# A change to a kernel

A Trainium2 kernel in Tile for eight cores. Each change is traced through the code before it is run; then its result is given, and at the end why.

## The inputs

From the reference program:

~~~python
D_MODEL = 1024
BATCH = 1
SEQ = 512
DEPTH = 1
PLE_DIM = 256
D_POOL = 512
POOL_WINDOWS = (2, 4, 8, 16)
N_POOL_GROUPS = len(POOL_WINDOWS)
POOL_GROUP = D_POOL // N_POOL_GROUPS
D_ATTN = D_MODEL - D_POOL
N_HEADS = 8
HEAD_DIM = D_ATTN // N_HEADS
MOBA_BLOCK = 256
MOBA_TOPK = 3
Q_CHUNK = 32
NUM_BUCKETS = 32
MAX_DISTANCE = 128
D_FF = 2816
CONV_WIDTH = 3
EPS = 1e-6
D_IN = D_POOL + 3 * D_ATTN
kernel_name = "hybrid_pool_moba_convffn_block"
_drawn_inputs = setup_float32
def setup_float32(seed: int = 0) -> dict:
    key = jax.random.key(0)
    ks = jax.random.split(key, 20)
    f32 = jnp.float32
    nrm = lambda k, shape, s: jax.random.normal(k, shape, f32) * s
    gain = lambda k: 1.0 + nrm(k, (DEPTH, D_MODEL), 0.05)
    return {
        "x": nrm(ks[0], (BATCH, SEQ, D_MODEL), 1.0),
        "p": nrm(ks[1], (DEPTH, BATCH, SEQ, PLE_DIM), 1.0),
        "rel_bias": nrm(ks[2], (NUM_BUCKETS, N_HEADS), 0.5),
        "g_mix_pre": gain(ks[3]),
        "g_mix_post": gain(ks[4]),
        "g_ffn_pre": gain(ks[5]),
        "g_ffn_post": gain(ks[6]),
        "w_in": nrm(ks[7], (DEPTH, D_MODEL, D_IN), D_MODEL ** -0.5),
        "w_pool": nrm(ks[8], (DEPTH, N_POOL_GROUPS, POOL_GROUP, POOL_GROUP), POOL_GROUP ** -0.5),
        "pool_scale": 1.0 + nrm(ks[9], (DEPTH, D_POOL), 0.1),
        "w_out": nrm(ks[10], (DEPTH, D_MODEL, D_MODEL), D_MODEL ** -0.5),
        "w_up": nrm(ks[11], (DEPTH, D_MODEL, 2 * D_FF), D_MODEL ** -0.5),
        "conv_w": nrm(ks[12], (DEPTH, CONV_WIDTH, D_FF), CONV_WIDTH ** -0.5),
        "conv_b": nrm(ks[13], (DEPTH, D_FF), 0.02),
        "w_down": nrm(ks[14], (DEPTH, D_FF, D_MODEL), D_FF ** -0.5),
        "w_ple": nrm(ks[15], (DEPTH, PLE_DIM, D_MODEL), PLE_DIM ** -0.5),
        "w_ple_gate": nrm(ks[16], (DEPTH, D_MODEL, D_MODEL), D_MODEL ** -0.5),
    }
def setup_float32(seed=0):
    import zlib
    import numpy as np
    out = dict(_drawn_inputs(seed))
    spreads = {}
    factors = {'conv_b': 5.198}
    for name, (base, spread) in spreads.items():
        noise = np.random.default_rng([zlib.crc32(name.encode()), seed]).standard_normal(out[name].shape)
        drawn = base * np.exp(spread * noise) if base else spread * noise
        out[name] = __import__('jax').numpy.asarray(drawn.astype(out[name].dtype))
    for name, factor in factors.items():
        out[name] = (out[name] * factor).astype(out[name].dtype)
    return out
def setup_inputs():
    return {k: jnp.asarray(v).astype(jnp.bfloat16) for k, v in setup_float32(0).items()}
~~~

## The kernel

This version passes the check below.

~~~python
import numpy as np
import ml_dtypes
import concourse.bass as bass
from concourse import mybir
BF = mybir.dt.bfloat16
F32 = mybir.dt.float32
AF = mybir.ActivationFunctionType
ALU = mybir.AluOpType
AX = mybir.AxisListType
RG = [list(range(8))]
EPS = 1e-6
NEG = -1.0e30
def input_shard_spec():
    C = ("core_a", "core_b", "hbm")
    return {
        "rel_bias": (None, C),
        "conv_w": (None, None, C),
        "conv_b": (None, C),
        "w_down": (None, C, None),
    }
def _bucket(d):
    n = np.maximum(d, 0)
    nf = np.maximum(n, 1).astype(np.float32)
    large = 16 + (np.log(nf / np.float32(16)) / np.float32(np.log(8.0)) * np.float32(16)).astype(np.int32)
    large = np.minimum(large, 31)
    return np.where(n < 16, n, large)
def _consts():
    c = np.zeros((128, 1152), np.float32)
    c[:, 0:128] = np.eye(128)
    c[:, 128:256] = np.eye(128)[::-1]
    d = 511 - np.arange(639)
    for e in range(639):
        if d[e] >= 0:
            c[_bucket(d[e : e + 1])[0], 384 + e] = 1.0
        else:
            c[32, 384 + e] = 1.0
    c[0, 1024:1088] = 1.0
    c[1, 1088:1152] = 1.0
    bands = np.zeros((4, 128, 272), np.float32)
    s = np.arange(128)[:, None]
    t = np.arange(128)[None, :]
    for g, w in enumerate((2, 4, 8, 16)):
        inw = (t >= s) & (t - s < w)
        bands[g, :, 0:128] = inw / np.minimum(t + 1, w) - (t == s)
        bands[g, :, 128:256] = inw / w - (t == s)
        t2 = np.arange(16)[None, :] + 128
        bands[g, :, 256:272] = ((t2 >= s) & (t2 - s < w)) / w
    pair = np.zeros((128, 128), np.float32)
    for p in range(128):
        pair[p, p] = pair[p, (p + 64) % 128] = 1.0 / 1024
    b = ml_dtypes.bfloat16
    return c[:, 0:256].astype(b), c[0:33, 384:1152].astype(b), bands.astype(b), pair
def kernel(tc, ins, outs):
    nc = tc.nc
    out = outs[0]
    x = ins["x"][0]
    eye_np, sel_np, bands_np, pair_np = _consts()
    eye_d = nc.inline_tensor(eye_np, name="eye_c")
    sel_d = nc.inline_tensor(sel_np, name="sel_c")
    band_d = nc.inline_tensor(bands_np, name="band_c")
    pair_d = nc.inline_tensor(pair_np, name="pair_c")
    KT = ((0, 128), (128, 128), (256, 96))
    mm = nc.tensor.matmul
    with (
        tc.sbuf_pool(name="sb", bufs=1) as pool,
        tc.sbuf_pool(name="wk", bufs=3) as wk,
        tc.psum_pool(name="ps", bufs=7) as pp,
        tc.psum_pool(name="pd", bufs=1) as pdm,
        tc.manual_schedule(),
    ):
        def ps(shape=(128, 512), dt=F32):
            return pp.tile(list(shape), dt, tag="bank", name="bank")
        def sb(shape, dt, name):
            return pool.tile(list(shape), dt, name=name)
        def after(later, earlier):
            tc.add_manual_dep(
                later.ins, earlier.ins.name,
                mybir.DependencyInfo(mybir.DependencyClass.Sync, mybir.DependencyReason.DATA),
                reason="load order",
            )
        plr = sb([128, 4, 64], BF, "plr")
        atr = sb([128, 4, 64], BF, "atr")
        hg = [sb([128, 8, 128], BF, f"hg{c}") for c in range(4)]
        CH = [(128 * b, 128) for b in range(4)]
        yr = [sb([128, 8, w], BF, f"yr{z}") for z, (_, w) in enumerate(CH)]
        allf = [sb([128, 8, 256], BF, f"allf{q}") for q in range(2)]
        shared = [t[:] for t in (plr, atr, *hg, *yr, *allf)]
        dm = pdm.tile([128, 512], F32, name="dm")
        zz = sb([128, 640], BF, "zz")
        def keep_busy(n):
            for _ in range(n):
                mm(dm[:], lhsT=zz[:, 512:640], rhs=zz[:, 0:512], start=True, stop=True)
        ld = nc.sync.dma_start
        ldg = nc.gpsimd.dma_start
        xT = [sb([128, 8, 128], BF, f"xT{i}") for i in range(4)]
        sq = [sb([128, 8, 128], BF, f"sq{i}") for i in range(4)]
        eye = sb([128, 256], BF, "eye")
        xload = [
            nc.sync.dma_start_transpose(out=xT[i][:], in_=x[128 * i : 128 * i + 128, :]) for i in range(4)
        ]
        after(xload[2], xload[0])
        ident = eye[:, 0:128]
        exch = eye[:, 128:256]
        rbx = sb([33, 1], BF, "rbx")
        sel = sb([33, 768], BF, "sel")
        gpre8 = sb([8, 128], BF, "gpre8")
        nc.vector.memset(rbx[32:33, :], NEG)
        nc.scalar.dma_start(out=eye[:], in_=eye_d[:, :])
        nc.scalar.dma_start(out=gpre8[:], in_=ins["g_mix_pre"][0].rearrange("(k p) -> k p", p=128))
        nc.scalar.dma_start(out=rbx[0:32, :], in_=ins["rel_bias"][:, :])
        nc.scalar.dma_start(out=sel[:], in_=sel_d[:, :])
        epst = sb([128, 1], F32, "epst")
        nc.vector.memset(epst[:], EPS)
        warm0 = sb([1, 1], F32, "warm0")
        nc.scalar.activation(warm0[:], epst[0:1, :], AF.Abs_reciprocal_sqrt)
        win = sb([128, 8, 4, 64], BF, "win")
        wv = ins["w_in"][0].rearrange("(k p) (s c) -> s p k c", p=128, s=4)
        SLOT = (3, 0, 1, 2)
        pidg = nc.gpsimd.partition_id()
        for s in (1, 2, 3, 0):
            dma = ldg(out=win[:, :, SLOT[s], :], in_=wv[s, :, :, bass.ds(pidg * 64, 64)])
            if s == 3:
                after(dma, xload[1])
        nc.vector.memset(zz[:], 0.0)
        mhalf = sb([128, 1], F32, "mhalf")
        nc.vector.memset(mhalf[:], -0.5)
        ones = sb([128, 128], BF, "ones")
        nc.vector.memset(ones[:], 1.0 / 1024)
        ones32 = sb([128, 128], F32, "ones32")
        nc.vector.memset(ones32[:], 1.0)
        st = sb([128, 8], F32, "st")
        nc.vector.memset(st[:, 7:8], 0.0)
        wpz = sb([128, 4, 4, 128], BF, "wpz")
        nc.vector.memset(wpz[:], 0.0)
        psc4 = sb([4, 128], BF, "psc4")
        cw4 = sb([4, 352], BF, "cw4")
        pairm = sb([128, 128], F32, "pairm")
        ldg(out=psc4[:], in_=ins["pool_scale"][0].rearrange("(g d) -> g d", d=128))
        ldg(out=cw4[0:3, :], in_=ins["conv_w"][0])
        ldg(out=cw4[3:4, :], in_=ins["conv_b"][:, :])
        ldg(out=pairm[:], in_=pair_d[:, :])
        wg = sb([128, 8, 4, 64], BF, "wg")
        gpre = sb([128, 8], BF, "gpre")
        def fold(s, eng=nc.vector):
            g3 = gpre[:].unsqueeze(2).to_broadcast([128, 8, 64])
            if s == 1:
                eng.scalar_tensor_tensor(
                    out=wg[:, :, 0, :], in0=win[:, :, 0, :], scalar=0.125, in1=g3, op0=ALU.mult, op1=ALU.mult
                )
            else:
                eng.tensor_tensor(wg[:, :, SLOT[s], :], win[:, :, SLOT[s], :], g3, op=ALU.mult)
        def square(i):
            nc.vector.tensor_tensor(sq[i][:], xT[i][:], xT[i][:], op=ALU.mult)
        keep_busy(6)
        square(0)
        pw_ = ps()
        pw2 = ps()
        pt = ps()
        wvec = sb([1, 640], BF, "wvec")
        Tb = sb([128, 512], BF, "Tb")
        mm(pt[:, 0:8], lhsT=gpre8[:], rhs=ident[0:8, 0:8], start=True, stop=True)
        nc.vector.tensor_copy(gpre[:], pt[:, 0:8])
        keep_busy(1)
        def bias_tile():
            mm(pw_[0:1, 0:320], lhsT=rbx[:], rhs=sel[:, 0:320], start=True, stop=True)
            mm(pw2[0:1, 0:320], lhsT=rbx[:], rhs=sel[:, 320:640], start=True, stop=True)
            nc.scalar.copy(wvec[:, 0:320], pw_[0:1, 0:320])
            wv_done = nc.scalar.copy(wvec[:, 320:640], pw2[0:1, 0:320])
            wv_ap = wvec[:]
            nc.scalar.dma_start(
                out=Tb[:], in_=bass.AP(tensor=wv_ap.tensor, offset=wv_ap.offset, ap=[wv_ap.ap[0], [1, 128], [1, 512]])
            )
            return wv_done
        fold(0, nc.gpsimd)
        pid = nc.sync.partition_id()
        band = sb([128, 272], BF, "band")
        ld(out=band[:], in_=band_d[bass.ds(pid // 2, 1), :, :].rearrange("o s c -> (o s) c"))
        psc = sb([128, 4], F32, "psc")
        cvw = sb([128, 3, 4], F32, "cvw")
        def columns():
            mm(dm[:, 12:16], lhsT=psc4[:], rhs=ident[0:4, 0:4], start=True, stop=True)
            for kt, (o, n) in enumerate(KT):
                mm(dm[0:n, 4 * kt : 4 * kt + 4], lhsT=cw4[:, o : o + n], rhs=ident[0:4, 0:4], start=True, stop=True)
            nc.vector.tensor_copy(psc[:], dm[:, 12:16])
            nc.vector.tensor_copy(cvw[:, 0:2, :], dm[:, 0:8].rearrange("p (k c) -> p k c", k=2))
            nc.vector.tensor_copy(cvw[0:96, 2, :], dm[0:96, 8:12])
        ps_qk = [ps(), ps()]
        A = [ps() for _ in range(4)]
        qT = sb([64, 512], BF, "qT")
        kT = sb([64, 512], BF, "kT")
        vu = sb([128, 4, 128], BF, "vu")
        rcb = sb([128, 4, 129], F32, "rcb")
        OT = sb([64, 8, 64], BF, "OT")
        plT = sb([64, 8, 64], BF, "plT")
        ssum = sb([128, 4], F32, "ssum")
        nmax = sb([128, 4], F32, "nmax")
        rinv = sb([128, 4], F32, "rinv")
        def mean_sq(i):
            for k in range(8):
                mm(A[i][:, 0:128], lhsT=ones[:], rhs=sq[i][:, k, :], start=(k == 0), stop=(k == 7))
            for k in range(8):
                mm(A[i][:, 128:129], lhsT=sq[i][:, k, :], rhs=ones[:, 0:1], start=(k == 0), stop=(k == 7))
        def ms_scale(i):
            nc.scalar.activation(rcb[:, i, :], A[i][:, 0:129], AF.Abs_reciprocal_sqrt, bias=epst[:])
        def project_qk(i):
            ts = slice(128 * (i % 2), 128 * (i % 2) + 128)
            for k in range(8):
                mm(
                    ps_qk[i // 2][:, ts], lhsT=wg[:, k, 0:2, :].rearrange("p s c -> p (s c)"), rhs=xT[i][:, k, :],
                    start=(k == 0), stop=(k == 7),
                )
        def evac_qk(z):
            for dst, p0 in ((kT, 64), (qT, 0)):
                nc.vector.tensor_tensor(
                    dst[:, 256 * z : 256 * z + 256].rearrange("p (i t) -> p i t", i=2),
                    ps_qk[z][p0 : p0 + 64, 0:256].rearrange("p (i t) -> p i t", i=2),
                    rcb[p0 : p0 + 64, 2 * z : 2 * z + 2, 0:128], op=ALU.mult,
                )
        def project_vu(i):
            for k in range(8):
                mm(
                    ps_vu[i // 2][:, i % 2, :], lhsT=xT[i][:, k, :],
                    rhs=wg[:, k, 2:4, :].rearrange("p s (a f) -> p s f a", f=4), start=(k == 0), stop=(k == 7),
                )
        def evac_vu(z):
            nc.vector.tensor_tensor(
                vu[:, 2 * z : 2 * z + 2, :], ps_vu[z][:],
                rcb[:, 2 * z : 2 * z + 2, 128:129].to_broadcast([128, 2, 128]), op=ALU.mult,
            )
        def pooling(i):
            c0 = 128 * (i % 2)
            mm(
                ps_pl[i // 2][0:64, c0 : c0 + 128], lhsT=vu[:, i, 64:128],
                rhs=band[:, 0:128] if i == 0 else band[:, 128:256], start=True, stop=(i == 0),
            )
            if i:
                mm(
                    ps_pl[i // 2][0:64, c0 : c0 + 16], lhsT=vu[:, i - 1, 64:128], rhs=band[:, 256:272],
                    start=False, stop=True,
                )
        S, P, PT = {}, {}, {}
        def scores(i):
            c0, n = 128 * i, 128 * i + 128
            S[i] = ps()
            mm(S[i][:, 0:n], lhsT=exch, rhs=Tb[:, 512 - n : 512], start=True, stop=False)
            mm(S[i][:, 0:n], lhsT=qT[:, c0:n], rhs=kT[:, 0:n], start=False, stop=True)
        def rowmax(i):
            n = 128 * i + 128
            nc.vector.tensor_reduce(out=nmax[:, i : i + 1], in_=S[i][:, 0:n], op=ALU.max, axis=AX.X, negate=True)
        dgi = [sb([128, 128], BF, f"dgi{i}") for i in range(4)]
        def softmax(i):
            n = 128 * i + 128
            P[i] = sb([128, 512], BF, f"P{i}")
            nc.scalar.activation(
                P[i][:, 0:n], S[i][:, 0:n], AF.Exp, bias=nmax[:, i : i + 1], accum_out=ssum[:, i : i + 1]
            )
        def rsum(i):
            nc.vector.reciprocal(rinv[:, i : i + 1], ssum[:, i : i + 1])
        def norm(i):
            nc.vector.tensor_scalar(
                out=dgi[i][:], in0=ident, scalar1=rinv[:, i : i + 1], scalar2=None, op0=ALU.mult
            )
        def flip_p(i):
            ptp = ps([128, 4, 128])
            for j in range(i + 1):
                mm(ptp[:, j, :], lhsT=P[i][:, 128 * j : 128 * j + 128], rhs=dgi[i][:], start=True, stop=True)
            return ptp
        def evac_p(i, ptp, eng):
            PT[i] = sb([128, 4, 128], BF, f"PT{i}")
            eng(PT[i][:, 0 : i + 1, :], ptp[:, 0 : i + 1, :])
        def values(i):
            ps_o = ps()
            for j in range(i + 1):
                mm(ps_o[0:64, 0:128], lhsT=vu[:, j, 0:64], rhs=PT[i][:, j, :], start=(j == 0), stop=(j == i))
            return (nc.scalar.copy if i % 2 == 0 else nc.vector.tensor_copy)(
                OT[:, :, 16 * i : 16 * i + 16], ps_o[0:64, 0:128].rearrange("p (j s) -> p s j", s=8)
            )
        mean_sq(0)
        nc.scalar.activation(sq[1][:], xT[1][:], AF.Square)
        ms_scale(0)
        fold(1)
        mean_sq(1)
        ms_scale(1)
        fold(2)
        wv_done = bias_tile()
        wo_p = sb([128, 4, 1024], BF, "wo_p")
        wo_a = sb([128, 4, 1024], BF, "wo_a")
        wov = ins["w_out"][0]
        woav = wov[512:1024].rearrange("(p f) n -> p f n", f=4)
        xo = sb([128, 512], BF, "xo")
        xov = x.rearrange("(j s) (h f) -> h j s f", s=8, h=2)
        gb = {}
        for g in range(4):
            dma = ld(
                out=wpz[32 * g : 32 * g + 32, :, g, :], in_=ins["w_pool"][0, g].rearrange("(p f) d -> p f d", f=4)
            )
            if g == 0:
                after(dma, wv_done)
            ld(out=wo_p[:, g, :], in_=wov[128 * g : 128 * g + 128, :])
        for h in range(2):
            ld(out=xo[64 * h : 64 * h + 64, :], in_=xov[h, :, bass.ds(pid, 1), :].rearrange("j s f -> (j s) f"))
        po = sb([64, 256], BF, "po")
        pov = ins["p"][0, 0].rearrange("(j s) c -> j s c", s=8)
        def load_gain(nm):
            gb[nm] = sb([128, 512], BF, nm + "_b")
            for h in range(2):
                ld(
                    out=gb[nm][64 * h : 64 * h + 64, :],
                    in_=ins[nm][0:1, 512 * h : 512 * h + 512].to_broadcast([64, 512]),
                )
        for f in range(3):
            ld(out=wo_a[:, f, :], in_=woav[:, f, :])
        load_gain("g_mix_post")
        load_gain("g_ffn_pre")
        project_qk(0)
        project_qk(1)
        square(2)
        mean_sq(2)
        ms_scale(2)
        square(3)
        project_qk(2)
        mean_sq(3)
        ms_scale(3)
        nc.scalar.activation(warm0[:], epst[0:1, :], AF.Exp)
        evac_qk(0)
        fold(3)
        project_qk(3)
        evac_qk(1)
        columns()
        ps_vu = [ps([128, 2, 128])]
        project_vu(0)
        scores(3)
        rowmax(3)
        scores(2)
        rowmax(2)
        project_vu(1)
        evac_vu(0)
        ps_vu.append(ps([128, 2, 128]))
        project_vu(2)
        scores(1)
        rowmax(1)
        project_vu(3)
        scores(0)
        with tc.collective(replica_groups=RG, shared_outs=shared, sems=13) as cc:
            sems = list(cc.sems)
            def exchange(dst, src, **word):
                sem = sems.pop(0)
                inc = cc.remote_dma_broadcast_einops(dst, src, remote_sem=sem, **word)
                cc.wait_inc(sem, inc, acquire=[dst])
            for i in (3, 2, 1):
                softmax(i)
            rsum(3)
            evac_vu(1)
            rowmax(0)
            ps_pl = [ps(), ps()]
            def evac_pl(z):
                return nc.scalar.copy(
                    plT[:, :, 32 * z : 32 * z + 32].rearrange("p s j -> p j s"),
                    ps_pl[z][0:64, 0:256].rearrange("p (j s) -> p j s", s=8),
                )
            pooling(0)
            pooling(1)
            evac_pl(0)
            softmax(0)
            norm(3)
            rsum(2)
            rsum(1)
            norm(2)
            rsum(0)
            norm(1)
            norm(0)
            keep_busy(1)
            pooling(2)
            pooling(3)
            pl_done = evac_pl(1)
            exchange(plr[:], plT[:], rearrange="R (f a) S t -> S (R a) f t", sizes={"a": 16})
            after(ld(out=wo_a[:, 3, :], in_=woav[:, 3, :]), pl_done)
            ld(out=po[:], in_=pov[:, bass.ds(pid, 1), :].rearrange("j s c -> (j s) c"))
            tp3 = flip_p(3)
            evac_p(3, tp3, nc.scalar.copy)
            tp2 = flip_p(2)
            evac_p(2, tp2, nc.vector.tensor_copy)
            tp1 = flip_p(1)
            evac_p(1, tp1, nc.scalar.copy)
            tp0 = flip_p(0)
            evac_p(0, tp0, nc.vector.tensor_copy)
            keep_busy(1)
            jk = [wk.tile([128, 512], F32, name="junk") for _ in range(2)]
            first_o = values(3)
            values(2)
            values(1)
            last_o = values(0)
            nc.scalar.activation(jk[0][:], xo[:], AF.Square, accum_out=st[:, 6:7])
            nc.scalar.activation(warm0[:], ssum[0:1, 0:1], AF.Abs_reciprocal_sqrt)
            mxT = sb([128, 4, 64], BF, "mxT")
            for z in range(2):
                gs = slice(2 * z, 2 * z + 2)
                ps_mx = ps([128, 2, 64])
                for g in (2 * z, 2 * z + 1):
                    for f in range(4):
                        mm(ps_mx[:, g % 2, :], lhsT=wpz[:, f, g, :], rhs=plr[:, f, :], start=(f == 0), stop=(f == 3))
                nc.vector.tensor_tensor(
                    mxT[:, gs, :], ps_mx[:], psc[:, gs].unsqueeze(2).to_broadcast([128, 2, 64]), op=ALU.mult
                )
            exchange(atr[:], OT[:], rearrange="R (f a) S t -> S (R a) f t", sizes={"a": 16})
            ps_y = [ps(), ps()]
            def proj_out(cb, kts):
                for kt in kts:
                    src = mxT if kt < 4 else atr
                    w = wo_p if kt < 4 else wo_a
                    for h in range(2):
                        c0 = 512 * h + 256 * cb
                        mm(
                            ps_y[cb][64 * h : 64 * h + 64, 0:256], lhsT=src[:, kt % 4, :],
                            rhs=w[:, kt % 4, c0 : c0 + 256], start=(kt == 0), stop=(kt == 7),
                        )
            pxx = sb([128, 128], F32, "pxx")
            nc.vector.tensor_scalar(out=pxx[:], in0=pairm[:], scalar1=st[:, 6:7], scalar2=None, op0=ALU.mult)
            xog = sb([128, 512], F32, "xog")
            nc.vector.scalar_tensor_tensor(
                out=xog[:], in0=xo[:], scalar=2.0, in1=gb["g_mix_post"][:], op0=ALU.mult, op1=ALU.mult
            )
            xg2 = sb([128, 512], BF, "xg2")
            nc.vector.tensor_tensor(xg2[:], xo[:], gb["g_ffn_pre"][:], op=ALU.mult)
            keep_busy(1)
            proj_out(0, range(8))
            proj_out(1, range(8))
            wup = sb([128, 8, 704], BF, "wup")
            wuv = ins["w_up"][0].rearrange("(h k p) (s c) -> k s p h c", h=2, p=128, s=2)
            KORD = [(c, h) for c in range(4) for h in range(2)]
            wu2 = wup[:].rearrange("p (h k) n -> k p h n", h=2)
            dma = ld(out=wu2[0, :, :, 0:352], in_=wuv[0, 0, :, :, bass.ds(pid * 352, 352)])
            after(dma, first_o)
            dma = ldg(out=wu2[0, :, :, 384:704], in_=wuv[0, 1, :, :, bass.ds(pidg * 352, 320)])
            after(dma, last_o)
            for c in range(1, 4):
                ld(out=wu2[c, :, :, 0:352], in_=wuv[c, 0, :, :, bass.ds(pid * 352, 352)])
                ldg(out=wu2[c, :, :, 384:704], in_=wuv[c, 1, :, :, bass.ds(pidg * 352, 320)])
            ld(
                out=wup[:, :, 352:384],
                in_=ins["w_up"][0].rearrange("(k p) (s c) -> s p k c", p=128, s=2)[1, :, :, bass.ds(pid * 352 + 320, 32)],
            )
            wple = sb([128, 2, 1024], BF, "wple")
            for k in range(2):
                ld(out=wple[:, k, :], in_=ins["w_ple"][0, 128 * k : 128 * k + 128, :])
            yg = sb([128, 512], F32, "yg")
            ygg = sb([128, 512], BF, "ygg")
            r = sb([128, 3], F32, "r")
            cs = [slice(0, 256), slice(256, 512)]
            ptp = ps([128, 2, 64], BF)
            for k in range(2):
                nc.tensor.transpose(ptp[:, k, :], po[:, 128 * k : 128 * k + 128], ident[0:64, 0:64])
            pT = sb([128, 2, 64], BF, "pT")
            pra, prb = ps(), ps()
            for cb in range(2):
                nc.vector.tensor_tensor(yg[:, cs[cb]], ps_y[cb][:, 0:256], gb["g_mix_post"][:, cs[cb]], op=ALU.mult)
                nc.scalar.activation(jk[0][:, cs[cb]], ps_y[cb][:, 0:256], AF.Square, accum_out=st[:, cb : cb + 1])
                mm(pra[:, 0:1], lhsT=pairm[:], rhs=st[:, cb : cb + 1], start=(cb == 0), stop=(cb == 1))
                if cb == 0:
                    mm(prb[:, 0:128], lhsT=ones32[:], rhs=pxx[:], start=True, stop=False)
                    keep_busy(1)
                nc.vector.scalar_tensor_tensor(
                    out=jk[1][:, cs[cb]], in0=yg[:, cs[cb]], scalar=1.0, in1=xog[:, cs[cb]], op0=ALU.mult,
                    op1=ALU.mult, accum_out=st[:, 2 + cb : 3 + cb],
                )
                if cb == 0:
                    nc.scalar.activation(jk[0][:, cs[cb]], yg[:, cs[cb]], AF.Square, accum_out=st[:, 4:5])
                    nc.scalar.copy(pT[:], ptp[:])
                else:
                    nc.vector.scalar_tensor_tensor(
                        out=jk[1][:, cs[cb]], in0=yg[:, cs[cb]], scalar=1.0, in1=yg[:, cs[cb]], op0=ALU.mult,
                        op1=ALU.mult, accum_out=st[:, 5:6],
                    )
                nc.gpsimd.tensor_tensor(ygg[:, cs[cb]], yg[:, cs[cb]], gb["g_ffn_pre"][:, cs[cb]], op=ALU.mult)
            nc.scalar.activation(r[:, 0:1], pra[:, 0:1], AF.Abs_reciprocal_sqrt, bias=epst[:])
            keep_busy(3)
            bc = sb([128, 2], F32, "bc")
            bs = sb([128, 1], F32, "bs")
            nc.vector.scalar_tensor_tensor(
                out=bc[:], in0=st[:, 4:6], scalar=r[:, 0:1], in1=st[:, 2:4], op0=ALU.mult, op1=ALU.add,
                accum_out=bs[:],
            )
            pss = sb([128, 128], F32, "pss")
            nc.vector.tensor_scalar(
                out=pss[:], in0=pairm[:], scalar1=bs[:], scalar2=r[:, 0:1], op0=ALU.mult, op1=ALU.mult
            )
            mm(prb[:, 0:128], lhsT=ones32[:], rhs=pss[:], start=False, stop=True)
            rb = sb([128, 128], F32, "rb")
            nc.scalar.activation(rb[:], prb[:, 0:128], AF.Abs_reciprocal_sqrt, bias=epst[:])
            keep_busy(1)
            xh = sb([128, 512], BF, "xh")
            pth = [ps([128, 2, 128], BF) for _ in range(2)]
            for cb in range(2):
                nc.vector.scalar_tensor_tensor(
                    out=xh[:, cs[cb]], in0=ygg[:, cs[cb]], scalar=r[:, 0:1], in1=xg2[:, cs[cb]], op0=ALU.mult,
                    op1=ALU.add,
                )
                for c in (2 * cb, 2 * cb + 1):
                    nc.tensor.transpose(pth[cb][:, c % 2, :], xh[:, 128 * c : 128 * c + 128], ident)
            keep_busy(1)
            for c in range(4):
                hT = sb([128, 128], BF, f"hT{c}")
                ht_done = nc.vector.tensor_tensor(hT[:], pth[c // 2][:, c % 2, :], rb[:], op=ALU.mult)
                exchange(hg[c][:], hT[:], repeat="R P F -> S P R F")
            keep_busy(2)
            nc.scalar.activation(warm0[:], epst[0:1, :], AF.Gelu_apprx_tanh)
            x1 = sb([128, 512], F32, "x1")
            nc.vector.scalar_tensor_tensor(
                out=x1[:], in0=yg[:], scalar=r[:, 0:1], in1=xo[:], op0=ALU.mult, op1=ALU.add
            )
            x1b = sb([128, 512], BF, "x1b")
            nc.vector.tensor_copy(x1b[:], x1[:])
            ps_p = ps()
            for k in range(2):
                for h in range(2):
                    mm(
                        ps_p[64 * h : 64 * h + 64, :], lhsT=pT[:, k, :], rhs=wple[:, k, 512 * h : 512 * h + 512],
                        start=(k == 0), stop=(k == 1),
                    )
            pwh = sb([128, 512], F32, "pwh")
            nc.scalar.activation(pwh[:], ps_p[:], AF.Copy, scale=0.5)
            act = {}
            GV = {}
            COL = {(0, 0): 0, (1, 0): 128, (2, 0): 256, (0, 1): 384, (1, 1): 512, (2, 1): 640}
            def up(kt, s, zs):
                o = COL[kt, s]
                if (kt, s) not in GV:
                    GV[kt, s] = ps()
                for z in zs:
                    c, h = KORD[z]
                    if (kt, s) == (2, 1):
                        for th in range(2):
                            m = mm(
                                GV[kt, s][64 * th : 64 * th + 64, 0:256].rearrange("p (r j) -> p r j", r=4),
                                lhsT=wup[:, 4 * h + c, o : o + 64],
                                rhs=hg[c][:, 4 * th : 4 * th + 4, 64 * h : 64 * h + 64],
                                start=(z == 0), stop=(z == 7),
                            )
                        continue
                    m = mm(
                        GV[kt, s][:].rearrange("p (r j) -> p r j", r=8), lhsT=wup[:, 4 * h + c, o : o + 128],
                        rhs=hg[c][:, :, 64 * h : 64 * h + 64], start=(z == 0), stop=(z == 7),
                    )
                return m
            def conv(kt):
                o, n = KT[kt]
                G = GV[kt, 0]
                cv = wk.tile([128, 512], F32, name="cv")
                nc.scalar.activation(
                    cv[0:n, :], G[0:n, :], AF.Identity, bias=cvw[0:n, kt, 3:4], scale=cvw[0:n, kt, 2:3]
                )
                c3 = cv[:].rearrange("p (r j) -> p r j", r=8)
                g3 = G[:].rearrange("p (r j) -> p r j", r=8)
                for tap, d in ((1, 1), (0, 2)):
                    w = cvw[0:n, kt, tap : tap + 1]
                    nc.vector.scalar_tensor_tensor(
                        out=cv[0:n, 64 * d : 512], in0=G[0:n, 0 : 512 - 64 * d], scalar=w,
                        in1=cv[0:n, 64 * d : 512], op0=ALU.mult, op1=ALU.add,
                    )
                    nc.vector.scalar_tensor_tensor(
                        out=c3[0:n, 0:d, 1:64], in0=g3[0:n, 8 - d : 8, 0:63], scalar=w, in1=c3[0:n, 0:d, 1:64],
                        op0=ALU.mult, op1=ALU.add,
                    )
                return cv
            def gelu(kt, cv):
                n = KT[kt][1]
                ge = wk.tile([128, 512], F32, name="ge")
                nc.scalar.activation(ge[0:n, :], cv[0:n, :], AF.Gelu_apprx_tanh)
                return ge
            def gated(kt, ge):
                a_ = sb([128, 4, 8, 16], BF, f"act{kt}")
                ar = a_[:].rearrange("p i r a -> p r i a")
                gr = ge[:].rearrange("p (r i a) -> p r i a", r=8, i=4)
                if kt < 2:
                    nc.vector.tensor_tensor(
                        ar, gr, GV[kt, 1][:].rearrange("p (r i a) -> p r i a", r=8, i=4), op=ALU.mult
                    )
                else:
                    for th in range(2):
                        rr = slice(4 * th, 4 * th + 4)
                        nc.vector.tensor_tensor(
                            ar[0:64, rr], gr[0:64, rr],
                            GV[2, 1][64 * th : 64 * th + 64, 0:256].rearrange("p (r i a) -> p r i a", r=4, i=4),
                            op=ALU.mult,
                        )
                    nc.vector.tensor_tensor(
                        ar[64:96], gr[64:96], GV[2, 0][96:128, :].rearrange("p (r i a) -> p r i a", r=8, i=4),
                        op=ALU.mult,
                    )
                act[kt] = a_
            for c in range(4):
                up(0, 0, (2 * c, 2 * c + 1))
                up(0, 1, (2 * c, 2 * c + 1))
            ptx = ps([128, 4, 128], BF)
            for c in range(4):
                nc.tensor.transpose(ptx[:, c, :], x1b[:, 128 * c : 128 * c + 128], ident)
            x1T = sb([128, 4, 128], BF, "x1T")
            nc.vector.tensor_copy(x1T[:], ptx[:])
            ge0 = gelu(0, conv(0))
            up(2, 0, range(8))
            gated(0, ge0)
            cv2 = conv(2)
            up(1, 0, range(8))
            up(2, 1, range(8))
            cv1 = conv(1)
            ge2 = gelu(2, cv2)
            gated(2, ge2)
            ge1 = gelu(1, cv1)
            up(1, 1, range(8))
            gated(1, ge1)
            wdn = sb([128, 3, 1024], BF, "wdn")
            for kt, (o, n) in enumerate(KT):
                dma = ld(out=wdn[0:n, kt, :], in_=ins["w_down"][0, o : o + n, :])
                if kt == 0:
                    after(dma, ht_done)
            load_gain("g_ffn_post")
            wgt = sb([128, 8, 1024], BF, "wgt")
            for k in range(4):
                ld(
                    out=wgt[:, 2 * k : 2 * k + 2, :],
                    in_=ins["w_ple_gate"][0, 256 * k : 256 * k + 256, :].rearrange("(j p) n -> p j n", p=128),
                )
            D = {}
            def down(z, i, kts):
                o_, w = CH[z]
                if (z, i) not in D:
                    D[z, i] = ps([128, 2, w])
                for kt in kts:
                    n = KT[kt][1]
                    mm(
                        D[z, i][:], lhsT=act[kt][0:n, i, :, :].rearrange("p r a -> p (r a)"),
                        rhs=wdn[0:n, kt, :].rearrange("p (h c) -> p h c", h=2)[:, :, o_ : o_ + w],
                        start=(kt == 0), stop=(kt == 1),
                    )
            def ship(z, i):
                if i % 2 and z == 0:
                    return nc.vector.tensor_copy(ysb[z][:, :, i, :], D[z, i][:])
                return nc.scalar.copy(ysb[z][:, :, i, :], D[z, i][:])
            ysb = [sb([128, 2, 4, w], BF, f"ysb{z}") for z, (_, w) in enumerate(CH)]
            def gate(dst, lhs, b, q, first, last):
                for hk in range(2):
                    for h in range(2):
                        c0 = 512 * h + 256 * q
                        mm(
                            dst[64 * h : 64 * h + 64, 0:256], lhsT=lhs[:, 64 * hk : 64 * hk + 64],
                            rhs=wgt[:, 4 * hk + b, c0 : c0 + 256], start=(first and hk == 0), stop=(last and hk == 1),
                        )
            z1 = sb([128, 2, 256], BF, "z1")
            st3 = sb([128, 5], F32, "st3")
            nc.vector.memset(st3[:, 4:5], 512 * EPS)
            yg2 = sb([128, 512], BF, "yg2")
            y2T = [sb([128, 128], BF, f"y2T{b}") for b in range(4)]
            tot = [sb([128, 128], F32, f"tot{b}") for b in range(3)]
            ps_d = ps()
            ps_z = [ps(), ps()]
            pz = {}
            def gate1(q, blocks=range(4)):
                if q not in pz:
                    pz[q] = ps()
                for b in blocks:
                    gate(pz[q], x1T[:, b, :], b, q, b == 0, b == 3)
                    if b == 3:
                        nc.scalar.copy(z1[:, q, :], pz[q][:, 0:256])
            def sum_dve(b):
                nc.vector.tensor_reduce(
                    out=tot[b][:], in_=yr[b][:].rearrange("p r c -> p c r"), op=ALU.add, axis=AX.X
                )
            def sum_pe():
                for rr in range(8):
                    mm(ps_d[:, 0:128], lhsT=ident, rhs=yr[3][:, rr, :], start=(rr == 0), stop=(rr == 7))
            def total(b):
                return tot[b][:] if b < 3 else ps_d[:, 0:128]
            def gain3(b, eng):
                c_ = slice(128 * b, 128 * b + 128)
                eng.tensor_tensor(yg2[:, c_], total(b), gb["g_ffn_post"][:, c_], op=ALU.mult)
            def square3(b):
                nc.scalar.activation(jk[0][:, 0:128], total(b), AF.Square, accum_out=st3[:, b : b + 1])
            def flip_y(b, eng, between=lambda: None):
                ptx = ps([128, 128], BF)
                nc.tensor.transpose(ptx[:], yg2[:, 128 * b : 128 * b + 128], ident)
                between()
                eng(y2T[b][:], ptx[:])
            for i in range(4):
                down(0, i, (0, 2))
            for z in range(4):
                for i in range(4):
                    down(z, i, (0, 2, 1) if z else (1,))
                    ship(z, i)
                    if (z, i) == (3, 0):
                        sum_dve(0)
                        gain3(0, nc.vector)
                    if (z, i) == (3, 1):
                        flip_y(0, nc.vector.tensor_copy, lambda: sum_dve(1))
                        gain3(1, nc.vector)
                exchange(
                    yr[z][:], ysb[z][:].rearrange("p h i c -> p (h i) c"), rearrange="R (S a) j c -> S (j a) R c",
                    sizes={"a": 16},
                )
            square3(0)
            square3(1)
            gate1(0)
            sum_dve(2)
            gain3(2, nc.vector)
            flip_y(1, nc.scalar.copy)
            for q in range(2):
                gate(ps_z[q], y2T[0], 0, q, True, False)
            square3(2)
            flip_y(2, nc.scalar.copy)
            sum_pe()
            square3(3)
            gain3(3, nc.vector)
            for q in range(2):
                gate(ps_z[q], y2T[1], 1, q, False, False)
            pr3 = ps()
            mm(pr3[:, 0:5], lhsT=pairm[:], rhs=st3[:], start=True, stop=True)
            m3 = sb([128, 1], F32, "m3")
            nc.vector.tensor_reduce(out=m3[:], in_=pr3[:, 0:5], op=ALU.add, axis=AX.X)
            flip_y(3, nc.vector.tensor_copy)
            nc.gpsimd.tensor_tensor(out=r[:, 2:3], in0=m3[:], in1=mhalf[:], op=ALU.pow)
            for q in range(2):
                gate(ps_z[q], y2T[2], 2, q, False, False)
            dg3 = sb([128, 128], BF, "dg3")
            rh = sb([128, 1], F32, "rh")
            x2 = sb([128, 512], F32, "x2")
            nc.vector.tensor_scalar(
                out=dg3[:], in0=ident, scalar1=r[:, 2:3], scalar2=m3[:], op0=ALU.mult, op1=ALU.mult
            )
            nc.vector.tensor_scalar(out=rh[:], in0=r[:, 2:3], scalar1=0.5, scalar2=None, op0=ALU.mult)
            ov = out[0].rearrange("(j r) (h q c) -> q h j r c", r=8, h=2, q=2)
            th = sb([128, 512], F32, "th")
            t3 = sb([128, 512], F32, "t3")
            pieces = ((0, 128, 0), (128, 128, 0), (256, 256, 1))
            for q in range(2):
                if q == 0:
                    gate(ps_z[0], y2T[3], 3, 0, False, False)
                    gate(ps_z[1], y2T[3], 3, 1, False, False)
                else:
                    gate1(1)
                for h in range(2):
                    mm(
                        ps_z[q][64 * h : 64 * h + 64, 0:256], lhsT=dg3[:, 64 * h : 64 * h + 64], rhs=z1[:, q, :],
                        start=False, stop=True,
                    )
                nc.vector.scalar_tensor_tensor(
                    out=x2[:, cs[q]], in0=yg2[:, cs[q]], scalar=r[:, 2:3], in1=x1[:, cs[q]], op0=ALU.mult,
                    op1=ALU.add,
                )
                for o_, w, q_ in pieces:
                    if q_ == q:
                        nc.scalar.activation(
                            th[:, o_ : o_ + w], ps_z[q][:, o_ - 256 * q : o_ - 256 * q + w], AF.Tanh, scale=rh[:]
                        )
            for o_, w, q in pieces:
                c_ = slice(o_, o_ + w)
                l_ = slice(o_ - 256 * q, o_ - 256 * q + w)
                nc.vector.scalar_tensor_tensor(
                    out=t3[:, c_], in0=th[:, c_], scalar=1.0, in1=pwh[:, c_], op0=ALU.add, op1=ALU.mult
                )
                fin = sb([128, w], BF, f"fin{o_}")
                nc.vector.tensor_tensor(fin[:], t3[:, c_], x2[:, c_], op=ALU.add)
                dst = allf[q][:, :, l_]
                exchange(dst, fin[:], repeat="R P F -> S P R F")
            for q in range(2):
                for h in range(2):
                    (nc.scalar.dma_start if h else ld)(out=ov[q, h], in_=allf[q][64 * h : 64 * h + 64, :, :])
~~~

## The check

Each version is built for the chip and then run in the instruction-level simulator with its race detector on. The run must end, and the outputs must be finite and agree with the reference within bounds. A version can fail by a data race, a semaphore race, a deadlock, NaN or inf, wrong values, a read of memory that it has not written, or a refusal by the build. The simulator fills memory that was never written with NaN and refuses most reads of bytes that still belong to an earlier tile. Tile gives a tile its slot at its first write; tiles of one tag take their slots in the order in which the code first writes them, while other ready work may be reordered; a deadlock over slots is found when the kernel is built. The race detector takes semaphore waits and drains, with what follows from them, as order. Queue order serves between TensorE's matmuls and transposes, except in the row-tile case below; on another engine it does not order a compute instruction's write after an earlier compute instruction's read, whatever the distance. It also counts as data races, when nothing orders them, two engines on one PSUM bank and 32-partition quadrant, reads included; two matmuls from different row tiles of one tiling mode into one bank and quadrant; and two Pool instructions in which different Q7 cores both read or both write the same 16 partitions, the cores being counted from each operand's start partition. A wait on an engine's compute instruction covers its earlier compute instructions. Most reads of SBUF or PSUM bytes last written under another tensor's name are refused, padding included.

## Change 1, to the kernel above

~~~diff
--- before.py
+++ after.py
@@ -105,7 +105,8 @@
         sel = sb([33, 768], BF, "sel")
         gpre8 = sb([8, 128], BF, "gpre8")
         nc.vector.memset(rbx[32:33, :], NEG)
-        nc.scalar.dma_start(out=eye[:], in_=eye_d[:, :])
+        eye8 = sb([8, 8], BF, "eye8")
+        nc.scalar.dma_start(out=eye8[:], in_=eye_d[0:8, 0:8])
         nc.scalar.dma_start(out=gpre8[:], in_=ins["g_mix_pre"][0].rearrange("(k p) -> k p", p=128))
         nc.scalar.dma_start(out=rbx[0:32, :], in_=ins["rel_bias"][:, :])
         nc.scalar.dma_start(out=sel[:], in_=sel_d[:, :])
@@ -158,7 +159,7 @@
         pt = ps()
         wvec = sb([1, 640], BF, "wvec")
         Tb = sb([128, 512], BF, "Tb")
-        mm(pt[:, 0:8], lhsT=gpre8[:], rhs=ident[0:8, 0:8], start=True, stop=True)
+        mm(pt[:, 0:8], lhsT=gpre8[:], rhs=eye8[:], start=True, stop=True)
         nc.vector.tensor_copy(gpre[:], pt[:, 0:8])
         keep_busy(1)
         def bias_tile():
@@ -172,6 +173,16 @@
             )
             return wv_done
         fold(0, nc.gpsimd)
+        gb = {}
+        def load_gain(nm, q=ld):
+            gb[nm] = sb([128, 512], BF, nm + "_b")
+            for h in range(2):
+                q(
+                    out=gb[nm][64 * h : 64 * h + 64, :],
+                    in_=ins[nm][0:1, 512 * h : 512 * h + 512].to_broadcast([64, 512]),
+                )
+        load_gain("g_mix_post", ldg)
+        load_gain("g_ffn_pre", ldg)
         pid = nc.sync.partition_id()
         band = sb([128, 272], BF, "band")
         ld(out=band[:], in_=band_d[bass.ds(pid // 2, 1), :, :].rearrange("o s c -> (o s) c"))
@@ -276,7 +287,8 @@
                 OT[:, :, 16 * i : 16 * i + 16], ps_o[0:64, 0:128].rearrange("p (j s) -> p s j", s=8)
             )
         mean_sq(0)
-        nc.scalar.activation(sq[1][:], xT[1][:], AF.Square)
+        sq1_done = nc.scalar.activation(sq[1][:], xT[1][:], AF.Square)
+        after(nc.scalar.dma_start(out=eye[:], in_=eye_d[:, :]), sq1_done)
         ms_scale(0)
         fold(1)
         mean_sq(1)
@@ -289,7 +301,6 @@
         woav = wov[512:1024].rearrange("(p f) n -> p f n", f=4)
         xo = sb([128, 512], BF, "xo")
         xov = x.rearrange("(j s) (h f) -> h j s f", s=8, h=2)
-        gb = {}
         for g in range(4):
             dma = ld(
                 out=wpz[32 * g : 32 * g + 32, :, g, :], in_=ins["w_pool"][0, g].rearrange("(p f) d -> p f d", f=4)
@@ -301,17 +312,8 @@
             ld(out=xo[64 * h : 64 * h + 64, :], in_=xov[h, :, bass.ds(pid, 1), :].rearrange("j s f -> (j s) f"))
         po = sb([64, 256], BF, "po")
         pov = ins["p"][0, 0].rearrange("(j s) c -> j s c", s=8)
-        def load_gain(nm):
-            gb[nm] = sb([128, 512], BF, nm + "_b")
-            for h in range(2):
-                ld(
-                    out=gb[nm][64 * h : 64 * h + 64, :],
-                    in_=ins[nm][0:1, 512 * h : 512 * h + 512].to_broadcast([64, 512]),
-                )
         for f in range(3):
             ld(out=wo_a[:, f, :], in_=woav[:, f, :])
-        load_gain("g_mix_post")
-        load_gain("g_ffn_pre")
         project_qk(0)
         project_qk(1)
         square(2)
@@ -333,25 +335,35 @@
         rowmax(3)
         scores(2)
         rowmax(2)
+        scores(1)
+        rowmax(1)
         project_vu(1)
         evac_vu(0)
+        scores(0)
+        rowmax(0)
         ps_vu.append(ps([128, 2, 128]))
         project_vu(2)
-        scores(1)
-        rowmax(1)
-        project_vu(3)
-        scores(0)
-        with tc.collective(replica_groups=RG, shared_outs=shared, sems=13) as cc:
+        with tc.collective(replica_groups=RG, shared_outs=shared, sems=14) as cc:
             sems = list(cc.sems)
             def exchange(dst, src, **word):
                 sem = sems.pop(0)
                 inc = cc.remote_dma_broadcast_einops(dst, src, remote_sem=sem, **word)
                 cc.wait_inc(sem, inc, acquire=[dst])
-            for i in (3, 2, 1):
+            for i in (3, 2, 1, 0):
                 softmax(i)
             rsum(3)
+            norm(3)
+            tp3 = flip_p(3)
+            project_vu(3)
+            evac_p(3, tp3, nc.scalar.copy)
+            rsum(2)
+            rsum(1)
+            norm(2)
+            norm(1)
+            rsum(0)
+            norm(0)
             evac_vu(1)
-            rowmax(0)
+            tp2 = flip_p(2)
             ps_pl = [ps(), ps()]
             def evac_pl(z):
                 return nc.scalar.copy(
@@ -361,29 +373,17 @@
             pooling(0)
             pooling(1)
             evac_pl(0)
-            softmax(0)
-            norm(3)
-            rsum(2)
-            rsum(1)
-            norm(2)
-            rsum(0)
-            norm(1)
-            norm(0)
-            keep_busy(1)
             pooling(2)
             pooling(3)
             pl_done = evac_pl(1)
             exchange(plr[:], plT[:], rearrange="R (f a) S t -> S (R a) f t", sizes={"a": 16})
             after(ld(out=wo_a[:, 3, :], in_=woav[:, 3, :]), pl_done)
             ld(out=po[:], in_=pov[:, bass.ds(pid, 1), :].rearrange("j s c -> (j s) c"))
-            tp3 = flip_p(3)
-            evac_p(3, tp3, nc.scalar.copy)
-            tp2 = flip_p(2)
             evac_p(2, tp2, nc.vector.tensor_copy)
             tp1 = flip_p(1)
-            evac_p(1, tp1, nc.scalar.copy)
+            evac_p(1, tp1, nc.vector.tensor_copy)
             tp0 = flip_p(0)
-            evac_p(0, tp0, nc.vector.tensor_copy)
+            evac_p(0, tp0, nc.scalar.copy)
             keep_busy(1)
             jk = [wk.tile([128, 512], F32, name="junk") for _ in range(2)]
             first_o = values(3)
@@ -405,14 +405,14 @@
             exchange(atr[:], OT[:], rearrange="R (f a) S t -> S (R a) f t", sizes={"a": 16})
             ps_y = [ps(), ps()]
             def proj_out(cb, kts):
-                for kt in kts:
+                for n, kt in enumerate(kts):
                     src = mxT if kt < 4 else atr
                     w = wo_p if kt < 4 else wo_a
                     for h in range(2):
                         c0 = 512 * h + 256 * cb
                         mm(
                             ps_y[cb][64 * h : 64 * h + 64, 0:256], lhsT=src[:, kt % 4, :],
-                            rhs=w[:, kt % 4, c0 : c0 + 256], start=(kt == 0), stop=(kt == 7),
+                            rhs=w[:, kt % 4, c0 : c0 + 256], start=(n == 0), stop=(n == 7),
                         )
             pxx = sb([128, 128], F32, "pxx")
             nc.vector.tensor_scalar(out=pxx[:], in0=pairm[:], scalar1=st[:, 6:7], scalar2=None, op0=ALU.mult)
@@ -423,8 +423,8 @@
             xg2 = sb([128, 512], BF, "xg2")
             nc.vector.tensor_tensor(xg2[:], xo[:], gb["g_ffn_pre"][:], op=ALU.mult)
             keep_busy(1)
-            proj_out(0, range(8))
-            proj_out(1, range(8))
+            for cb in range(2):
+                proj_out(cb, (4, 5, 6, 0, 1, 2, 3, 7))
             wup = sb([128, 8, 704], BF, "wup")
             wuv = ins["w_up"][0].rearrange("(h k p) (s c) -> k s p h c", h=2, p=128, s=2)
             KORD = [(c, h) for c in range(4) for h in range(2)]
@@ -583,9 +583,8 @@
                             GV[2, 1][64 * th : 64 * th + 64, 0:256].rearrange("p (r i a) -> p r i a", r=4, i=4),
                             op=ALU.mult,
                         )
-                    nc.vector.tensor_tensor(
-                        ar[64:96], gr[64:96], GV[2, 0][96:128, :].rearrange("p (r i a) -> p r i a", r=8, i=4),
-                        op=ALU.mult,
+                    nc.gpsimd.tensor_tensor(
+                        ar[64:96], gr[64:96], vz[64:96].rearrange("p (r i a) -> p r i a", r=8, i=4), op=ALU.mult
                     )
                 act[kt] = a_
             for c in range(4):
@@ -595,11 +594,13 @@
             for c in range(4):
                 nc.tensor.transpose(ptx[:, c, :], x1b[:, 128 * c : 128 * c + 128], ident)
             x1T = sb([128, 4, 128], BF, "x1T")
-            nc.vector.tensor_copy(x1T[:], ptx[:])
+            nc.scalar.copy(x1T[:], ptx[:])
             ge0 = gelu(0, conv(0))
             up(2, 0, range(8))
             gated(0, ge0)
             cv2 = conv(2)
+            vz = sb([128, 512], F32, "vz")
+            nc.scalar.copy(vz[64:96, :], GV[2, 0][96:128, :])
             up(1, 0, range(8))
             up(2, 1, range(8))
             cv1 = conv(1)
@@ -680,8 +681,9 @@
                 nc.tensor.transpose(ptx[:], yg2[:, 128 * b : 128 * b + 128], ident)
                 between()
                 eng(y2T[b][:], ptx[:])
-            for i in range(4):
-                down(0, i, (0, 2))
+            for kt in (0, 2):
+                for i in range(4):
+                    down(0, i, (kt,))
             for z in range(4):
                 for i in range(4):
                     down(z, i, (0, 2, 1) if z else (1,))
@@ -717,8 +719,6 @@
             nc.vector.tensor_reduce(out=m3[:], in_=pr3[:, 0:5], op=ALU.add, axis=AX.X)
             flip_y(3, nc.vector.tensor_copy)
             nc.gpsimd.tensor_tensor(out=r[:, 2:3], in0=m3[:], in1=mhalf[:], op=ALU.pow)
-            for q in range(2):
-                gate(ps_z[q], y2T[2], 2, q, False, False)
             dg3 = sb([128, 128], BF, "dg3")
             rh = sb([128, 1], F32, "rh")
             x2 = sb([128, 512], F32, "x2")
@@ -729,13 +729,12 @@
             ov = out[0].rearrange("(j r) (h q c) -> q h j r c", r=8, h=2, q=2)
             th = sb([128, 512], F32, "th")
             t3 = sb([128, 512], F32, "t3")
-            pieces = ((0, 128, 0), (128, 128, 0), (256, 256, 1))
+            pieces = [(128 * b, 128, b // 2) for b in range(4)]
             for q in range(2):
+                gate(ps_z[q], y2T[2], 2, q, False, False)
+                gate(ps_z[q], y2T[3], 3, q, False, False)
                 if q == 0:
-                    gate(ps_z[0], y2T[3], 3, 0, False, False)
-                    gate(ps_z[1], y2T[3], 3, 1, False, False)
-                else:
-                    gate1(1)
+                    gate1(1, (0, 1))
                 for h in range(2):
                     mm(
                         ps_z[q][64 * h : 64 * h + 64, 0:256], lhsT=dg3[:, 64 * h : 64 * h + 64], rhs=z1[:, q, :],
@@ -750,6 +749,8 @@
                         nc.scalar.activation(
                             th[:, o_ : o_ + w], ps_z[q][:, o_ - 256 * q : o_ - 256 * q + w], AF.Tanh, scale=rh[:]
                         )
+                if q == 0:
+                    gate1(1, (2, 3))
             for o_, w, q in pieces:
                 c_ = slice(o_, o_ + w)
                 l_ = slice(o_ - 256 * q, o_ - 256 * q + w)
~~~

### Trace

1. Hunks in order.
 a. `eye8` (8x8 BF) is loaded on the scalar queue in place of `eye`; the `gpre` matmul uses `eye8[:]`.
 b. `load_gain` moves up with a queue argument; two gains load through `ldg`.
 c. `eye` loads after `sq1_done`, before `ms_scale(0)`. The old `gb = {}` and `load_gain` go.
 d. `scores(1)`, `rowmax(1)`, `scores(0)`, `rowmax(0)` move earlier; `sems` goes 13 to 14; softmax, `norm`, `flip_p(3)`, `project_vu(3)` and `flip_p(2)` are reordered (tag "bank", 7 slots); two evacuations change engine.
 e. `proj_out` runs kt as 4,5,6,0,1,2,3,7, with start/stop by position.
 f. `vz` [128,512] F32: ACT copies `GV[2, 0][96:128]` into it, and a Pool multiply reads it. The `x1T` copy moves to ACT.
 g. `down(0, i, ...)` runs kt outer, i inner.
 h. The tail has four 128-wide pieces, and `gate1(1)` is split into (0,1) and (2,3).

2. `eye8`: `eye_d[0:8, 0:8]` is the corner of `np.eye(128)`, an 8x8 identity. `gpre8` has 8 partitions and so has `eye8`, both starting at 0, so K = 8 and the output is [128, 8]. Who reads `eye` before its new load? `bias_tile` uses `rbx` and `sel`; `mean_sq` uses `ones`; `fold` uses `win` and `gpre`. The first reads of `ident` and `exch` are in `columns()`, then `scores(3)`, both after the new `dma_start`. Its added wait is on an ACT square that needs only `xT[1]`, already loading on sync. No cycle and no early read.

3. Gains: `gb` exists before both calls. The loads follow `fold(0, nc.gpsimd)` on Pool, which waits for `win` slot 3 and `gpre`; `gpre` needs `gpre8`, `eye8` and one DVE copy. Nothing there waits on the gains. The transfers are plain BF to BF, which the Pool queue takes; repeated source rows are allowed, since the Trainium skill's DMA page says a source may repeat while a destination may not. The first reads are `xog` and `xg2`, much later. The later `load_gain("g_ffn_post")` takes the default `ld`.

4. Could the attention order deadlock over the seven slots? First writes in order: pt, A0, A1, pw_, pw2, ps_qk0, A2, ps_qk1, A3, vu0, S3, S2, S1, S0, vu1, tp3, tp2, pl0, pl1, tp1, tp0, then ps_o. The A tiles are released by `ms_scale`, pw_ and pw2 by the `wvec` copies, and ps_qk by `evac_qk`, all traced before vu0.
 At S1 the live set is vu0, S3, S2, S1: 4. S0 makes 5. vu1 makes 6 even with vu0 unreleased, and tp3 makes 7. tp3 therefore fits with no release at all.
 tp2 needs one release: `evac_vu(0)` frees vu0 after `project_vu(1)`, which precedes tp2 on PE. pl0 and pl1 need more: S3..S0 are freed by softmaxes that lie before `evac_p(3, ...)` on ACT, and tp3 by that copy. None needs a PE instruction after pl0.

5. Do the queues cross? PE: S3, S2, S1, vu(1), S0, vu(2), flip 3, vu(3), flip 2, pooling. DVE: rowmax 3, 2, 1, `evac_vu(0)`, rowmax 0, rsum 3, norm 3, rsum 2, rsum 1, norm 2, norm 1, rsum 0, norm 0, `evac_vu(1)`. ACT: softmax 3, 2, 1, 0, then `evac_p(3)`.
 Flip 3 waits norm 3, which waits softmax 3, which waits rowmax 3: all backed by earlier PE work. Softmax 0 waits rowmax 0, which waits S0, ahead of flip 3 on PE. `evac_vu(1)` waits `project_vu(3)`, which waits nothing behind flip 3. Flip 2 waits norm 2, ahead of `evac_vu(1)` on DVE. No loop closes.

6. Values there: `values(3)` reads `vu[:, 0..3]`, written by `evac_vu(0)` and `evac_vu(1)`, both earlier. `pooling(0)` follows `evac_vu(1)`. `norm(i)` always follows `rsum(i)`, and `rsum(i)` follows `softmax(i)`. In `ps_vu[1]`, the `start` of `project_vu(3)` clears the bank's bits, but the column group of `project_vu(2)` is complete and its data stay; the PSUM page says `first_mm` clears bits, not data. Flip 3 between them is in another bank.

7. `proj_out`: n = 0 is kt 4 with start, `atr[:, 0]` against `wo_a[:, 0]`; a middle trip, n = 3, is kt 0 with `mxT` and `wo_p`; n = 7 is kt 7 with stop, `wo_a[:, 3]`. All eight kt appear once. The halves h = 0 and 1 write partitions 0-63 and 64-127, so each start clears only its own quadrants. The sum is unchanged.

8. `vz`: `COL[2, 0]` = 256, so rows 96..127 of `GV[2, 0]` are wup columns 352..383, the last 32 value columns. ACT writes them to `vz[64:96]`. Pool reads `gr[64:96]` (gelu wrote 0:96) and `vz[64:96]` and writes `act2[64:96]`: all SBUF, all starting at 64, three free dimensions each. Pool has no PSUM operand. Is `vz` bound when `gated` reads it? `gated(0, ge0)` skips that branch, and `gated(2, ge2)` comes after the assignment.
 Does a Pool neighbour on different Q7 cores touch those bytes? The previous Pool arithmetic is `ygg`, other bytes, and upstream of `vz` through `xh`, `hT` and `hg`. The next is `pow`, downstream of `act2` through `m3`. Both are ordered by waits.

9. Does the ACT copy of `GV[2, 0]` collide with `conv(2)` on DVE? The conv reads rows 0:96, quadrants 0-2, while the copy reads quadrant 3; on that geometry no quadrant is shared. If the scheduler orders them by bank anyway, ACT waits on DVE's conv(2), whose own inputs are earlier on ACT (`cv`, `ge0`): no loop. The `x1T` copy reads a BF PSUM tile, legal for ScalarE.

10. `down`: kt 0 over i = 0..3 opens four banks with start; kt 2 adds without start; kt 1 later stops. Each `D[0, i]` is its own tile, so no start clears another's bits. First-write order is unchanged. `act[2]` is read only after DVE and Pool have both written it.

11. Tail. Exchanges: plr 1, atr 1, hg 4, yr 4, pieces 4, total 14, equal to `sems=14`, so `pop(0)` never runs dry. Pieces are 0, 128, 256, 384, each 128 wide, with q = 0, 0, 1, 1; `l_` is 0:128 and 128:256 for each q, covering `allf[q]`. The `fin` tiles match in width and have distinct names.
 PE at q = 0: y2T2 and y2T3 into `ps_z[0]`, blocks 0 and 1 into `pz[1]`, the dg3 matmul closes `ps_z[0]`, then blocks 2 and 3. Block 0 starts and block 3 stops, and the ACT copy into `z1[:, 1]` follows. At q = 1 the dg3 matmul reads it. Each of the four blocks reaches each `ps_z[q]` once: 0 and 1 earlier, 2 and 3 here. ACT's Tanh for q = 0 waits on the dg3 matmul already issued before blocks 2 and 3, so the `z1` copy behind it is not blocked. The slot for `pz[1]` is available: only `ps_z[0]`, `ps_z[1]` and short-lived tiles remain.

12. Weighing: `vz` adds 2 KiB per partition, `eye8` little, and the `fin` total is unchanged. No fault was met. The riskiest new access is the Pool multiply reading `vz[64:96]`, closed by `nc.scalar.copy(vz[64:96, :], GV[2, 0][96:128, :])`, traced before it and writing exactly those rows. Next is the seven-slot count, closed in step 4. The forecast is a pass.

Verdict before the run: it passes the check (chance of passing: 89 in 100).

### Result

The version passed the check.

## Why change 1 passed

A near version deadlocked:

~~~text
concourse.bass_interp.DeadlockException: Deadlock detected!
Core 0, ins I-238, InstDMACopy from kernel.py::290 deadlocked waiting for instruction I-239, InstActivation from kernel.py::290 to complete in instruction I-238
Core 0, ins I-239, InstActivation from kernel.py::290 deadlocked waiting for instruction I-238, InstDMACopy from kernel.py::290 to start in instruction I-239
Core 0, ins I-240, InstActivation from kernel.py::215 deadlocked waiting for instruction I-239, InstActivation from kernel.py::290 to start in instruction I-240
[cut]
~~~

From that version to this one:

~~~diff
--- before.py
+++ after.py
@@ -288,5 +288,6 @@
             )
         mean_sq(0)
-        after(nc.scalar.dma_start(out=eye[:], in_=eye_d[:, :]), nc.scalar.activation(sq[1][:], xT[1][:], AF.Square))
+        sq1_done = nc.scalar.activation(sq[1][:], xT[1][:], AF.Square)
+        after(nc.scalar.dma_start(out=eye[:], in_=eye_d[:, :]), sq1_done)
         ms_scale(0)
         fold(1)
~~~

The easiest place to break was the late load of `eye`. It is issued on the scalar queue and made to wait for a ScalarE instruction. The wait can be met only if that instruction stands before the DMA on the queue. The line `sq1_done = nc.scalar.activation(sq[1][:], xT[1][:], AF.Square)` puts it there. `after(nc.scalar.dma_start(out=eye[:], in_=eye_d[:, :]), sq1_done)` then issues the DMA.

The near version nested both calls inside `after(...)`. Python evaluates arguments from left to right, so it issued the DMA first and the activation second. Its message shows the loop: DMA I-238 waits for activation I-239 to complete, and I-239 waits for I-238 to start. I-240, likely the next ScalarE activation, queues behind I-239. The message shows that I-239 cannot pass I-238; the rule comes from `tc.manual_schedule()`, under which each engine issues in the order of the code.

In the passing version the activation needs `xT[1]`, whose load is on the sync queue, and nothing that the `eye` load produces. The load may be this late because `rhs=eye8[:]` feeds the early `gpre` matmul, and `columns()`, traced later, is the first reader of `ident`.

On a chip. No chip run of this version is shown, and a pass in the simulator leaves that open.

The trace in hindsight. The forecast was right. Step 2 decided the point: it found that the added wait rests on a square that "needs only `xT[1]`" and saw no cycle. It did not state the deciding fact, that the activation is issued before the DMA on the same queue; step 12 ranked another access as the riskiest.

Step 9 is false in "whose own inputs are earlier on ACT (`cv`, `ge0`)": `conv(2)` reads `cv`, `G` and `cvw`. `ge0` is read by `gated(0, ge0)`, which stands before it on the Vector queue. The conclusion of no loop is unaffected.

Recounted, 1 + 1 + 4 + 4 + 4 = 14 exchanges, and vu0, S3, S2, S1, S0, vu1 and tp3 make seven slots. The pass settles both doubts for the check.

To carry over. When a DMA is made to wait for an instruction on its own issuing engine, check that this instruction is issued first; under `tc.manual_schedule()`, nested calls in one argument list are issued from left to right.
